# A change to a kernel

A Trainium2 kernel in Tile for eight cores. Each change is traced through the code before it is run; then its result is given, and at the end why.

## The inputs

From the reference program:

~~~python
D_MODEL = 1024
BATCH = 1
SEQ = 512
DEPTH = 1
N_META = 16
CHUNK = 128
PAD = CHUNK - N_META
RET_HEADS = 4
RET_DK = D_MODEL // RET_HEADS
RET_DV = 2 * RET_DK
SB_HEADS = D_MODEL // 64
SB_DH = 64
D_FF = -(-8 * D_MODEL // (3 * 256)) * 256
ROPE_BASE = 10000.0
NORM_EPS = 1e-6
GN_EPS = 1e-5
PROJ_SPLIT = (
    RET_HEADS * RET_DK,
    RET_HEADS * RET_DK,
    RET_HEADS * RET_DV,
    RET_HEADS * RET_DV,
    SB_HEADS * SB_DH,
    SB_HEADS * SB_DH,
    SB_HEADS * SB_DH,
    D_MODEL,
    D_MODEL,
)
PROJ_WIDTH = sum(PROJ_SPLIT)
kernel_name = "hybrid_retention_stickbreaking_block"
_drawn_inputs = setup_float32
def setup_float32(seed: int = 0) -> dict:
    key = jax.random.key(0)
    ks = jax.random.split(key, 12)
    f32 = jnp.float32
    nrm = lambda k, shape, fan: jax.random.normal(k, shape, f32) * (fan ** -0.5)
    gain = lambda k: 1.0 + 0.02 * jax.random.normal(k, (DEPTH, D_MODEL), f32)
    return {
        "x": jax.random.normal(ks[0], (BATCH, SEQ, D_MODEL), f32),
        "meta_tokens": jax.random.normal(ks[1], (N_META, D_MODEL), f32),
        "w_in": nrm(ks[2], (DEPTH, D_MODEL, PROJ_WIDTH), D_MODEL),
        "w_ret_out": nrm(ks[3], (DEPTH, RET_HEADS * RET_DV, D_MODEL), RET_HEADS * RET_DV),
        "w_sb_out": nrm(ks[4], (DEPTH, SB_HEADS * SB_DH, D_MODEL), SB_HEADS * SB_DH),
        "w_out": nrm(ks[5], (DEPTH, D_MODEL, D_MODEL), D_MODEL),
        "w_ffn_in": nrm(ks[6], (DEPTH, D_MODEL, 2 * D_FF), D_MODEL),
        "w_ffn_out": nrm(ks[7], (DEPTH, D_FF, D_MODEL), D_FF),
        "norm_mix_pre": gain(ks[8]),
        "norm_mix_post": gain(ks[9]),
        "norm_ffn_pre": gain(ks[10]),
        "norm_ffn_post": gain(ks[11]),
    }
def setup_float32(seed=0):
    import zlib
    import numpy as np
    out = dict(_drawn_inputs(seed))
    spreads = {}
    factors = {'norm_mix_post': 3.466, 'norm_ffn_pre': 3.518, 'norm_ffn_post': 4.904}
    for name, (base, spread) in spreads.items():
        noise = np.random.default_rng([zlib.crc32(name.encode()), seed]).standard_normal(out[name].shape)
        drawn = base * np.exp(spread * noise) if base else spread * noise
        out[name] = __import__('jax').numpy.asarray(drawn.astype(out[name].dtype))
    for name, factor in factors.items():
        out[name] = (out[name] * factor).astype(out[name].dtype)
    return out
def setup_inputs():
    return {k: jnp.asarray(v).astype(jnp.bfloat16) for k, v in setup_float32(0).items()}
~~~

## The kernel

This version passes the check below.

~~~python
import numpy as np
import ml_dtypes
from concourse import mybir, bass
from concourse.libnrt import PhysicalAddress, get_dma_mask_from_physical, logical_to_physical_core_id
AF = mybir.ActivationFunctionType
ALU = mybir.AluOpType
BF = mybir.dt.bfloat16
F32 = mybir.dt.float32
ALL = [list(range(8))]
NEG = -1.0e30
def input_shard_spec():
    return {}
def _tables():
    bf = ml_dtypes.bfloat16
    half = 128
    inv = 10000.0 ** (-np.arange(half, dtype=np.float64) / half)
    pos = np.concatenate([np.arange(512) + 16, np.arange(16)]).astype(np.float64)
    ang = inv[:, None] * pos[None, :]
    rot = np.concatenate([np.cos(ang), np.sin(ang)], axis=1)
    decay = np.zeros((4, 128, 1024))
    s = np.arange(128)[:, None].astype(np.float64)
    t = np.arange(512)[None, :].astype(np.float64)
    for h in range(4):
        lg = np.log1p(-(2.0 ** (-5.0 - h)))
        decay[h, :, :512] = np.where(t >= s, np.exp(lg * np.maximum(t - s, 0)), 0.0) / 16.0
        decay[h, :16, 512:] = np.exp(lg * (16 + t - s[:16])) / 16.0
    i = np.arange(128)
    ident = np.eye(128)
    tri = -(i[:, None] >= i[None, :]).astype(np.float64)
    ones = -np.ones((128, 128))
    mask = np.where(i[:, None] >= i[None, :], NEG, 0.0)
    quad = (i[:, None] % 32 == i[None, :] % 32).astype(np.float64)
    sel = np.zeros((128, 256))
    for a in range(2):
        for q in range(4):
            sel[4 * a + q, 128 * a + 32 * q:128 * a + 32 * q + 32] = 1.0
    pair = (i[:, None] % 64 == i[None, :] % 64).astype(np.float64)
    seg = lambda n: np.concatenate([np.full((n, 16), v) for v in (1, 0, 2, 0)], axis=1)
    trim = np.zeros((128, 64))
    trim[0:16, 0:16] = trim[32:48, 32:48] = tri[:16, :16]
    mats = np.concatenate([ident, tri, ones, mask, trim, -1.0 * (seg(128) == 1), -1.0 * (seg(128) == 2), np.zeros((128, 64)), pair, quad, sel], axis=1)
    return rot.astype(bf), decay.astype(bf), mats.astype(bf)
def kernel(tc, ins, outs):
    nc = tc.nc
    rot_np, decay_np, mats_np = _tables()
    rot_d = nc.inline_tensor(rot_np, name="rot_tab")
    decay_d = nc.inline_tensor(decay_np, name="decay_tab")
    mats_d = nc.inline_tensor(mats_np, name="mats_tab")
    pid = nc.sync.partition_id()
    head = pid // 2
    x, meta = ins["x"], ins["meta_tokens"]
    w_in = ins["w_in"]
    import contextlib
    with contextlib.ExitStack() as es:
        es.enter_context(tc.manual_schedule(engines={mybir.EngineType.PE, mybir.EngineType.Activation, mybir.EngineType.DVE, mybir.EngineType.Pool, mybir.EngineType.SP}))
        pool = es.enter_context(tc.sbuf_pool(name="sb", bufs=1))
        ps = es.enter_context(tc.psum_pool(name="ps", bufs=8))
        tags = {"scr": "kq", "xown": "xm", "th": "w_sq", "yc": "w_sk", "sgo": "w_sv", "kraw": "td", "sbr": "ysT", "gt": "td",
                "h2T": "wz", "xs": "t0", "xbuf": "t0", "h2allB": "t4", "w_qk": "t4", "w_fo1": "w_ro", "w_fo2": "w_so", "scr2": "hnT", "w_f": "spaT", "rallA": "t6", "rallB": "t7",
                "r1": "t6", "r2": "t7", "actA": "r3", "krc": "tb", "qrc": "tb", "krs": "tc", "qrs": "tc", "ysnd": "rot",
                "diag": "tb", "trawA": "skT", "trawB": "grawA", "rbA": "tc", "rbB": "qr"}
        def T(shape, dt, name):
            return pool.tile(shape, dt, name=name, tag=tags.get(name, name))
        def P(shape=(128, 512), dt=F32):
            return ps.tile(list(shape), dt, name="bank", tag="bank")
        load = nc.sync.dma_start
        def after(ld, other):
            tc.add_manual_dep(ld.ins, other.ins.name, mybir.DependencyInfo(mybir.DependencyClass.Sync, mybir.DependencyReason.DATA), reason="load after exchange")
        mats = T([128, 10, 128], BF, "mats")
        xs = T([128, 4, 1024], BF, "xs")
        load(out=xs[:, 0, :], in_=x[0, 0:128, :])
        nc.scalar.dma_start(out=mats[:, 0, :], in_=mats_d[:, 0:128])
        for c in range(1, 4):
            load(out=xs[:, c, :], in_=x[0, 128 * c:128 * (c + 1), :])
        xm = T([48, 1024], BF, "xm")
        nc.gpsimd.memset(xm[:], 0.0)
        nc.scalar.dma_start(out=xm[0:16, :], in_=meta[:, :])
        nc.scalar.dma_start(out=xm[32:48, :], in_=meta[:, :])
        ident, tri, nones, mask = (mats[:, i, :] for i in range(4))
        qsel = [mats[:8, 8 + a, :] for a in range(2)]
        trim = mats[:64, 4, 0:64]
        nonem = (mats[:, 4, 64:128], mats[:, 5, 0:64])
        gpre = T([128, 8], BF, "gpre")
        nc.scalar.dma_start(out=gpre[:], in_=ins["norm_mix_pre"][0, :].rearrange("(k p) -> p k", p=128))
        def wload(name, col0, n, mult):
            t = T([128, 8, n], BF, name)
            load(out=t[:], in_=w_in[0, :, bass.ds(mult * n + col0, n)].rearrange("(k p) c -> p k c", p=128))
            return t
        w_sq = T([128, 8, 128], BF, "w_sq")
        for a in range(2):
            load(out=w_sq[:, 4 * a:4 * a + 4, :], in_=w_in[0, 512 * a:512 * a + 512, bass.ds(pid * 128 + 6144, 128)].rearrange("(k p) c -> p k c", p=128))
        w_sk = wload("w_sk", 7168, 128, pid)
        load(out=mats[:, 1:10, :], in_=mats_d[:, 128:1280].rearrange("p (a b) -> p a b", a=9))
        w_sv = wload("w_sv", 8192, 128, pid)
        w_qk = T([128, 8, 256], BF, "w_qk")
        load(out=w_qk[:], in_=w_in[0, :, bass.ds((pid + 1) % 2 * 1024 + head * 256, 256)].rearrange("(k p) c -> p k c", p=128))
        rot = T([128, 2, 528], BF, "rot")
        load(out=rot[:], in_=rot_d[:, :].rearrange("p (a t) -> p a t", a=2))
        w_rv = wload("w_rv", 2048, 256, pid)
        dec = T([128, 2, 512], BF, "dec")
        load(out=dec[:], in_=decay_d[bass.ds(head, 1), :, :].rearrange("o p (a t) -> p (o a) t", a=2))
        w_rg = wload("w_rg", 4096, 256, pid)
        w_g = T([128, 8, 256], BF, "w_g")
        load(out=w_g[:], in_=w_in[0, :, bass.ds(pid % 2 * 1024 + pid // 2 * 256 + 9216, 256)].rearrange("(k p) c -> p k c", p=128))
        xown = T([64, 1024], BF, "xown")
        for a in range(2):
            load(out=xown[32 * a:32 * a + 32, :], in_=x[0, bass.ds(pid * 32 + 256 * a, 32), :])
        grow = T([8, 256], BF, "grow")
        load(out=grow[0:4, :], in_=ins["norm_mix_post"][0, :].rearrange("(q c) -> q c", q=4))
        load(out=grow[4:8, :], in_=ins["norm_ffn_post"][0, :].rearrange("(q c) -> q c", q=4))
        gffn = T([128, 8], BF, "gffn")
        load(out=gffn[:], in_=ins["norm_ffn_pre"][0, :].rearrange("(k p) -> p k", p=128))
        wz = T([128, 512], BF, "wz")
        nc.vector.memset(wz[:], 0.0)
        def warm(n):
            b = P()
            for i in range(n):
                nc.tensor.matmul(b[:], lhsT=wz[:, 0:128], rhs=wz[:], start=i == 0, stop=i == n - 1)
        warm(8)
        nhalf = T([128, 8], F32, "nhalf")
        nc.gpsimd.memset(nhalf[:], -0.5)
        hnT = T([128, 8, 560], BF, "hnT")
        junk = T([128, 1024], BF, "junk")
        junk2 = T([128, 1024], BF, "junk2")
        gpf = T([128, 8], F32, "gpf")
        nc.vector.tensor_copy(gpf[:], gpre[:])
        tiny = T([128, 1], F32, "tiny")
        nc.gpsimd.memset(tiny[:], 0.0)
        nc.scalar.activation(tiny[:], tiny[:], AF.Softplus)
        ssq = T([128, 5], F32, "ssq")
        nc.gpsimd.memset(ssq[:], 1.0)
        identf = T([128, 128], F32, "identf")
        pts = [P((128, 2, 512), BF) for _ in range(4)]
        ptm = P((128, 8, 48), BF)
        def square(eng, src, p, c):
            if eng == "a":
                nc.scalar.activation(junk[:p], src, AF.Square, accum_out=ssq[:p, c:c + 1])
            else:
                nc.vector.scalar_tensor_tensor(junk2[:p], src, 1.0, src, op0=ALU.mult, op1=ALU.mult, accum_out=ssq[:p, c:c + 1])
        for c in range(4):
            for k in range(8):
                nc.tensor.transpose(pts[k // 2][:, k % 2, 128 * c:128 * c + 128], xs[:, c, 128 * k:128 * k + 128], ident)
        for k in range(8):
            nc.tensor.transpose(ptm[:, k, :], xm[:, 128 * k:128 * k + 128], ident[:48, :48])
        square("a", xs[:, 0, :], 128, 0)
        square("d", xs[:, 1, :], 128, 1)
        square("a", xs[:, 2, :], 128, 2)
        for k in range(8):
            if k % 2 == 0:
                nc.scalar.activation(hnT[:, k, 0:512], pts[k // 2][:, k % 2, :], AF.Copy, scale=gpf[:, k:k + 1])
            else:
                nc.vector.tensor_scalar(hnT[:, k, 0:512], pts[k // 2][:, k % 2, :], gpf[:, k:k + 1], None, op0=ALU.mult)
        square("d", xs[:, 3, :], 128, 3)
        square("a", xm[:], 48, 4)
        nc.vector.tensor_tensor(hnT[:, :, 512:560], ptm[:], gpre[:].unsqueeze(2).to_broadcast([128, 8, 48]), op=ALU.mult)
        nc.gpsimd.tensor_copy(identf[:], ident)
        quadm = T([128, 128], F32, "quadm")
        nc.gpsimd.tensor_copy(quadm[:], mats[:, 7, :])
        ms5 = T([128, 5], F32, "ms5")
        rs5 = T([128, 5], F32, "rs5")
        rsq = T([128, 5], F32, "rsq")
        nc.vector.tensor_scalar(ms5[:], ssq[:], 1.0 / 1024, 1e-6, op0=ALU.mult, op1=ALU.add)
        nc.gpsimd.tensor_tensor(rs5[:], ms5[:], nhalf[:, 0:5], op=ALU.pow)
        def projT(w, lo, with_meta=False):
            b = P()
            for k in range(8):
                nc.tensor.matmul(b[:], lhsT=w[:, k, lo:lo + 128], rhs=hnT[:, k, 0:512], start=k == 0, stop=k == 7)
            m = None
            if with_meta:
                m = P((128, 16))
                for k in range(8):
                    nc.tensor.matmul(m[:], lhsT=w[:, k, lo:lo + 128], rhs=hnT[:, k, 512:528], start=k == 0, stop=k == 7)
            return b, m
        def vproj(w, n, mm):
            per = 512 // n
            out = []
            for g in range(4 // per):
                b = P((128, per, n))
                for i in range(per):
                    c = g * per + i
                    for k in range(8):
                        nc.tensor.matmul(b[:, i, :], lhsT=hnT[:, k, 128 * c:128 * c + 128], rhs=w[:, k, :], start=k == 0, stop=k == 7)
                out.append(b)
            m = P((mm, n))
            for k in range(8):
                nc.tensor.matmul(m[:], lhsT=hnT[:, k, 512:512 + mm], rhs=w[:, k, :], start=k == 0, stop=k == 7)
            return out, m
        def halfproj(w, a):
            b = P((128, 2, 256))
            for e in range(2):
                for k in range(8):
                    nc.tensor.matmul(b[:, e, :], lhsT=w[:, k, 128 * e:128 * e + 128], rhs=hnT[:, k, 256 * a:256 * a + 256], start=k == 0, stop=k == 7)
            return b
        sent = {}
        def exchange(cc, n, dst, src, **pattern):
            sent[n] = cc, cc.remote_dma_broadcast_einops(dst, src, remote_sem=cc.sems[int(n[1:])], **pattern), dst
            return cc.last_trigger
        def receive(*ns):
            for n in ns:
                cc, i, dst = sent[n]
                cc.wait_inc(cc.sems[int(n[1:])], i, acquire=[dst])
        A2A = dict(rearrange="R p e S f -> S p R e f")
        own2 = lambda t: t.rearrange("p e (s f) -> p e s f", s=8)
        ysall = T([128, 8, 2, 32], BF, "ysall")
        gall = [T([128, 8, 2, 32], BF, "gall" + n) for n in "AB"]
        yall = [T([128, 8, 2, 32], BF, "yall" + n) for n in "AB"]
        tall = [T([128, 8, 2, 32], BF, "tall" + n) for n in "AB"]
        kq = T([128, 2, 1056], BF, "kq")
        cm1 = tc.collective(replica_groups=ALL, shared_outs=[t[:] for t in [ysall, yall[0], tall[0], gall[0]]] + [kq[:, 1, :]], sems=5)
        cc1 = cm1.__enter__()
        bq, _ = projT(w_sq, 0)
        rsb = T([128, 512], F32, "rsb")
        br = P()
        bk, m = projT(w_sk, 0, True)
        (bv,), msv = vproj(w_sv, 128, 48)
        for c in range(4):
            nc.tensor.matmul(br[:, 128 * c:128 * c + 128], lhsT=rs5[:, c:c + 1].to_broadcast([128, 128]), rhs=identf[:], start=True, stop=True)
        brm = P((128, 16))
        nc.tensor.matmul(brm[:], lhsT=rs5[:16, 4:5].to_broadcast([16, 128]), rhs=identf[:16, :16], start=True, stop=True)
        nc.scalar.activation(rsb[:], br[:], AF.Copy)
        rsbm = T([128, 16], F32, "rsbm")
        nc.scalar.activation(rsbm[:], brm[:], AF.Copy)
        nc.vector.tensor_tensor(rsq[:], rs5[:], rs5[:], op=ALU.mult)
        sqT = T([128, 512], BF, "sqT")
        nc.vector.scalar_tensor_tensor(sqT[:], bq[:], 0.125, rsb[:], op0=ALU.mult, op1=ALU.mult)
        skT = T([128, 512], BF, "skT")
        nc.vector.tensor_tensor(skT[:], bk[:], rsb[:], op=ALU.mult)
        skm = T([128, 64], BF, "skm")
        nc.gpsimd.memset(skm[:], 0.0)
        for h in range(2):
            nc.vector.tensor_tensor(skm[64 * h:64 * h + 64, 32 * h:32 * h + 16], m[64 * h:64 * h + 64, :], rsbm[64 * h:64 * h + 64, :], op=ALU.mult)
        sv = T([128, 5, 128], BF, "sv")
        nc.gpsimd.memset(sv[:, 0, :], 0.0)
        for c in range(4):
            nc.vector.tensor_scalar(sv[:, 1 + c, :], bv[:, c, :], rs5[:, c:c + 1], None, op0=ALU.mult)
        for h in range(2):
            nc.vector.tensor_scalar(sv[32 * h:32 * h + 16, 0, 64 * h:64 * h + 64], msv[32 * h:32 * h + 16, 64 * h:64 * h + 64], rs5[32 * h:32 * h + 16, 4:5], None, op0=ALU.mult)
        kraw = T([128, 2, 528], BF, "kraw")
        for i in range(2):
            b, m = projT(w_qk, 128 * i, True)
            nc.scalar.activation(kraw[:, i, 0:512], b[:], AF.Copy)
            nc.vector.tensor_copy(kraw[:, i, 512:528], m[:])
        tcos = T([128, 2, 528], BF, "krc")
        tsin = T([128, 2, 528], BF, "krs")
        own = kq[:, 0, :].rearrange("p (a t) -> p a t", a=2)
        kr = T([128, 2, 640], BF, "kr")
        qr = T([128, 2, 512], BF, "qr")
        nc.gpsimd.memset(kr[:, :, 528:640], 0.0)
        nc.vector.tensor_tensor(tcos[:], kraw[:], rot[:, 0:1, :].to_broadcast([128, 2, 528]), op=ALU.mult)
        nc.vector.tensor_tensor(tsin[:], kraw[:], rot[:, 1:2, :].to_broadcast([128, 2, 528]), op=ALU.mult)
        nc.vector.tensor_tensor(own[:, 0, :], tcos[:, 0, :], tsin[:, 1, :], op=ALU.subtract)
        rotated = nc.vector.tensor_tensor(own[:, 1, :], tcos[:, 1, :], tsin[:, 0, :], op=ALU.add)
        def phys(arm, r):
            return logical_to_physical_core_id(arm.logical - arm.logical % 8 + r, arm.node_id_4, trn_type="TRN2")
        def send(cc, n, arm, r, src, dst):
            pd = phys(arm, r)
            mask = get_dma_mask_from_physical(arm.pa.phys, pd)
            pa = PhysicalAddress.from_phys(pd)
            cc.remote_dma_fused([bass.RemoteDMATransfer(dma_engine_mask=mask, src=bass.Src(src), dst=bass.Dst(dst, rid=pa.rid, pnc=pa.pnc, write_sem=cc.sems[n].sem))])
        def lanes(arm, r, to):
            return bin(get_dma_mask_from_physical(phys(arm, r), phys(arm, to))).count("1")
        for arm in tc.SwitchCoreId([mybir.EngineType.Pool]):
            me = arm.logical % 8
            send(cc1, 1, arm, me ^ 1, kq[:, 0, :], kq[:, 1, :])
            cc1.wait_inc(cc1.sems[1], lanes(arm, me ^ 1, me), acquire=[kq[:, 1, :]])
        w_ro = T([128, 16, 1024], BF, "w_ro")
        w_so = T([128, 8, 1024], BF, "w_so")
        w_o = T([128, 8, 1024], BF, "w_o")
        w_fo = [T([128, 8, 1024], BF, "w_fo0")]
        wf = ins["w_ffn_out"][0].rearrange("(r q) c -> q r c", q=352)
        def rows(t, src, k0, n=4):
            return load(out=t[:, k0:k0 + n, :], in_=src[0, 128 * k0:128 * (k0 + n), :].rearrange("(k p) c -> p k c", p=128))
        vpid = nc.vector.partition_id()
        def kq_select():
            nc.vector.tensor_copy(kr[:, :, 0:528], kq[:, bass.ds(vpid % 2, 1), :].rearrange("p o (a t) -> p (o a) t", a=2))
            nc.vector.tensor_copy(qr[:], kq[:, bass.ds((vpid + 1) % 2, 1), :].rearrange("p o (a t) -> p (o a) t", a=2)[:, :, 0:512])
        def q0(j):
            return max(j - 1, 0) * 128
        def nrow(j):
            return 16 if j == 0 else 128
        banks = [[(0, 1, 0)], [(1, 1, 0)], [(0, 2, 0), (0, 4, 384)], [(1, 2, 0), (1, 4, 384)], [(0, 3, 0)], [(1, 3, 0)]]
        where = {(h, j): (i, lo) for i, bk in enumerate(banks) for h, j, lo in bk}
        wide = [512, 512, 512, 512, 256, 256]
        spaT = T([128, 14, 512], BF, "spaT")
        sp, aT = spaT[:, 0:7, :], spaT[:, 7:14, :]
        def view(t, h, j, lo, hi):
            i, c = where[h, j]
            return t[:, i, c + lo - q0(j):c + hi - q0(j)]
        def zmm(group, tiles, final):
            todo = [(t, e) for t, i in zip(tiles, group) for e in banks[i]]
            todo.sort(key=lambda te: te[1][2])
            for t, (h, j, lo) in todo:
                n = 512 - q0(j)
                k0 = 128 * (j - 1)
                nc.tensor.matmul(t[:, lo:lo + n], lhsT=skT[64 * h:64 * h + 64, k0:k0 + 128], rhs=sqT[64 * h:64 * h + 64, q0(j):512], start=lo == 0, stop=False)
            for t, (h, j, lo) in todo:
                nc.tensor.matmul(t[:, lo:lo + 128], lhsT=ident, rhs=mask, start=False, stop=final and (lo > 0 or j != 2))
        def soft(group):
            tiles = [P() for _ in group]
            zmm(group, tiles, True)
            for t, i in zip(tiles, group):
                nc.scalar.activation(sp[:, i, 0:wide[i]], t[:, 0:wide[i]], AF.Softplus)
        def zmeta(stop):
            t = P()
            nc.tensor.matmul(t[:64, :], lhsT=skm[:], rhs=sqT[:], start=True, stop=stop)
            return t
        soft((0, 1, 2, 3, 4, 5))
        t = zmeta(True)
        nc.scalar.activation(sp[:64, 6, :], t[:64, :], AF.Softplus)
        nc.scalar.activation(tiny[:], tiny[:], AF.Exp)
        r3 = T([128, 2, 512], BF, "r3")
        r2 = T([128, 2, 512], BF, "r2")
        r1 = T([128, 2, 512], BF, "r1")
        for h in range(2):
            for dst, j, src in ((r3, 3, None), (r2, 2, r3), (r1, 1, r2)):
                a0, a1 = q0(j), q0(j) + 128
                nc.vector.tensor_copy(dst[:, h, a0:a1], view(sp, h, j, a0, a1))
                other = view(sp, h, 4, 384, 512) if src is None else src[:, h, a1:512]
                nc.vector.tensor_tensor(dst[:, h, a1:512], view(sp, h, j, a1, 512), other, op=ALU.add)
        def attn(group):
            tiles = [P() for _ in group]
            zmm(group, tiles, False)
            for t, i in zip(tiles, group):
                for h, j, lo in banks[i]:
                    n = 512 - q0(j)
                    nc.tensor.matmul(t[:, lo:lo + n], lhsT=tri, rhs=sp[:, i, lo:lo + n], start=False, stop=j == 4)
                    if j < 4:
                        src, t0 = {1: (r2, 128), 2: (r3, 256), 3: (None, 384)}[j]
                        rhs = view(sp, h, 4, 384, 512) if src is None else src[:, h, t0:512]
                        nc.tensor.matmul(t[:, lo + t0 - q0(j):lo + n], lhsT=nones, rhs=rhs, start=False, stop=j != 2)
                nc.scalar.activation(aT[:, i, 0:wide[i]], t[:, 0:wide[i]], AF.Exp)
        def attn_meta():
            t = zmeta(False)
            nc.tensor.matmul(t[:64, :], lhsT=trim, rhs=sp[:64, 6, :], start=False, stop=False)
            for h in range(2):
                nc.tensor.matmul(t[:64, :], lhsT=nonem[h], rhs=r1[:, h, :], start=False, stop=h == 1)
            nc.scalar.activation(aT[:64, 6, :], t[:64, :], AF.Exp)
        marks = {}
        xo = T([128, 2, 256], BF, "xo")
        gmf = T([128, 2, 256], BF, "gmf")
        gmp, gfp = gmf[:, 0, :], gmf[:, 1, :]
        sso = T([64, 1], F32, "sso")
        mso, rso, rsh, r2n = (T([128, 2], F32, n) for n in ("mso", "rso", "rsh", "r2n"))
        sso2 = T([64, 2], F32, "sso2")
        nc.gpsimd.memset(sso2[:], 0.0)
        csum = T([128, 2], F32, "csum")
        def own_norm():
            nc.vector.scalar_tensor_tensor(junk2[:64, :], xown[:], 1.0, xown[:], op0=ALU.mult, op1=ALU.mult, accum_out=sso[:])
            for a in range(2):
                nc.vector.tensor_copy(sso2[32 * a:32 * a + 32, a:a + 1], sso[32 * a:32 * a + 32])
            bo = P((128, 2))
            nc.tensor.matmul(bo[:], lhsT=quadm[:64, :], rhs=sso2[:], start=True, stop=True)
            nc.vector.tensor_scalar(csum[:], bo[:], 1024e-6, None, op0=ALU.add)
            nc.vector.tensor_scalar(mso[:], csum[:], 1.0 / 1024, None, op0=ALU.mult)
            nc.gpsimd.tensor_tensor(rso[:], mso[:], nhalf[:, 0:2], op=ALU.pow)
            nc.vector.tensor_scalar(rsh[:], rso[:], 0.5, None, op0=ALU.mult)
            nc.vector.scalar_tensor_tensor(r2n[:], rso[:], -1.0 / 512, rso[:], op0=ALU.mult, op1=ALU.mult)
        def own_rows():
            bx = P((128, 2, 256))
            for a in range(2):
                for q in range(4):
                    nc.tensor.matmul(bx[32 * q:32 * q + 32, a, :], lhsT=ident[:64, 32 * a:32 * a + 32], rhs=xown[:, 256 * q:256 * q + 256], start=True, stop=True, tile_position=(0, 32 * q))
            bgain = P((128, 2, 256))
            for a in range(2):
                nc.tensor.matmul(bgain[:, a, :], lhsT=qsel[a], rhs=grow[:], start=True, stop=True)
            nc.scalar.activation(xo[:], bx[:], AF.Copy)
            nc.scalar.activation(gmf[:], bgain[:], AF.Copy)
        rv = T([128, 5, 256], BF, "rv")
        nc.gpsimd.memset(rv[:, 0, :], 0.0)
        def rv_meta():
            m = P((16, 256))
            for k in range(8):
                nc.tensor.matmul(m[:], lhsT=hnT[:, k, 512:528], rhs=w_rv[:, k, :], start=k == 0, stop=k == 7)
            nc.scalar.activation(rv[:16, 0, :], m[:], AF.Copy)
        def rv_mm(b, c, ks=range(8)):
            for k in ks:
                nc.tensor.matmul(b[:, c % 2, :], lhsT=hnT[:, k, 128 * c:128 * c + 128], rhs=w_rv[:, k, :], start=k == 0, stop=k == 7)
        def rv_copy(a, b):
            nc.scalar.activation(rv[:, 1 + 2 * a:3 + 2 * a, :], b[:], AF.Copy)
        graw = [T([128, 2, 256], BF, "graw" + n) for n in "AB"]
        th = T([128, 2, 512], BF, "th")
        sgo = T([128, 2, 512], BF, "sgo")
        rsh_b = lambda a: rsb[:, 256 * a:256 * a + 256].unsqueeze(1).to_broadcast([128, 2, 256])
        def gate_send(a, b):
            marks['g', a] = nc.vector.tensor_tensor(graw[a][:], b[:], rsh_b(a), op=ALU.mult)
            return exchange(*((cc2, "b8") if a else (cc1, "a0")), gall[a][:], own2(graw[a][:]), **A2A)
        def gate_own(a):
            g = gall[a][:].rearrange("p r e f -> p (r e f)")
            nc.scalar.activation(th[:, a, :], g, AF.Tanh, scale=0.5)
            marks['go', a] = nc.vector.scalar_tensor_tensor(sgo[:, a, :], th[:, a, :], 1.0, g, op0=ALU.add, op1=ALU.mult)
        traw = [T([128, 2, 256], BF, "traw" + n) for n in "AB"]
        gt = T([128, 2, 256], F32, "gt")
        def merge_gate(a, b):
            nc.vector.tensor_tensor(gt[:], b[:], rsh_b(a), op=ALU.mult)
            marks["t", a] = nc.scalar.activation(traw[a][:], gt[:], AF.Tanh, scale=0.5)
            return exchange(*((cc2, "b7") if a else (cc1, "a2")), tall[a][:], own2(traw[a][:]), **A2A)
        sc = T([128, 5, 512], BF, "sc")
        parts = {0: [[(0, 0, 256), (1, 0, 256)], [(2, 128, 256)]],
                 1: [[(0, 256, 512), (1, 256, 512)], [(2, 256, 512), (3, 256, 512)], [(4, 384, 512)]]}
        ysnd = T([128, 2, 2, 256], BF, "ysnd")
        def scores_mm(a):
            for part in parts[a]:
                bank = P()
                lo = 0
                for j, t0, t1 in part:
                    k0 = 512 if j == 0 else 128 * (j - 1)
                    for i in range(2):
                        nc.tensor.matmul(bank[:, lo:lo + t1 - t0], lhsT=kr[:, i, k0:k0 + 128], rhs=qr[:, i, t0:t1], start=i == 0, stop=i == 1)
                    lo += t1 - t0
                yield part, bank
        def scores(a, banks):
            for part, bank in banks:
                lo = 0
                for j, t0, t1 in part:
                    n = t1 - t0
                    d = dec[:, 1, t0:t1] if j == 0 else dec[:, 0, t0 - q0(j):t1 - q0(j)]
                    marks['s', a] = nc.vector.scalar_tensor_tensor(sc[:, j, t0:t1], bank[:, lo:lo + n], rsq[:, (j + 4) % 5:(j + 4) % 5 + 1], d, op0=ALU.mult, op1=ALU.mult)
                    lo += n
        def ret_out(a):
            bank = P((128, 2, 256))
            js = [(j, t0, t1) for part in parts[a] for j, t0, t1 in part]
            for e in range(2):
                for j, t0, t1 in js:
                    nc.tensor.matmul(bank[:, e, t0 - 256 * a:t1 - 256 * a], lhsT=rv[:, j, 128 * e:128 * e + 128], rhs=sc[:, j, t0:t1], start=j == 0, stop=j == js[-1][0])
            marks['y', a] = nc.scalar.activation(ysnd[:, a], bank[:], AF.Copy)
            return exchange(*((cc2, "b6") if a else (cc1, "a3")), yall[a][:], own2(ysnd[:, a]), **A2A)
        yc = T([128, 2, 512], BF, "yc")
        uT = T([128, 2, 16, 32], BF, "uT")
        v4 = T([128, 2], F32, "v4")
        rs1 = T([128, 2], F32, "rs1")
        rsm = T([128, 2, 4], F32, "rsm")
        mask4 = T([128, 4], F32, "mask4")
        nc.vector.tensor_reduce(mask4[:], ident.rearrange("p (h f) -> p h f", h=4), op=ALU.add, axis=mybir.AxisListType.X)
        rs4 = T([128, 2, 4], F32, "rs4")
        diag = T([128, 2, 4, 128], BF, "diag")
        def mean(a):
            b = P((128, 4, 32))
            yv = yall[a][:].rearrange("p (h r) e f -> p h (r e) f", r=2)
            for i in range(4):
                nc.tensor.matmul(b[:], lhsT=nones, rhs=yv[:, :, i, :], start=i == 0, stop=i == 3)
            return b
        def center(a, b):
            yv = yall[a][:].rearrange("p (h r) e f -> p h (r e) f", r=2)
            sq = th[:, a, :].rearrange("p (i h f) -> p h i f", i=4, h=4)
            for h in range(4):
                y = yc[:, a, 128 * h:128 * h + 128].rearrange("p (i f) -> p i f", i=4)
                nc.vector.scalar_tensor_tensor(y, b[:, h:h + 1, :].to_broadcast([128, 4, 32]), 1.0 / 512, yv[:, h], op0=ALU.mult, op1=ALU.add)
                nc.scalar.activation(sq[:, h], y, AF.Square)
            nc.vector.tensor_tensor(uT[:, a].rearrange("p k f -> p (k f)"), yc[:, a, :], sgo[:, a, :], op=ALU.mult)
        def deviation(a):
            b = P((128, 1))
            for i in range(4):
                nc.tensor.matmul(b[:], lhsT=th[:, a, 128 * i:128 * i + 128], rhs=nones[:, 0:1], start=i == 0, stop=i == 3)
            nc.vector.tensor_scalar(v4[:, a:a + 1], b[:], r2n[:, a:a + 1], 1e-5, op0=ALU.mult, op1=ALU.add)
            nc.gpsimd.tensor_tensor(rs1[:, a:a + 1], v4[:, a:a + 1], nhalf[:, 0:1], op=ALU.pow)
        def diagonals(a):
            nc.vector.tensor_scalar(rsm[:, a, :], mask4[:], rs1[:, a:a + 1], rsh[:, a:a + 1], op0=ALU.mult, op1=ALU.mult)
            b = P((128, 4))
            nc.tensor.matmul(b[:], lhsT=quadm[:], rhs=rsm[:, a, :], start=True, stop=True)
            nc.vector.tensor_copy(rs4[:, a, :], b[:])
            for h in range(4):
                nc.vector.tensor_scalar(diag[:, a, h, :], ident, rs4[:, a, h:h + 1], None, op0=ALU.mult)
        def ro(a, between=None):
            rb = T([128, 4, 256], BF, "rb" + "AB"[a])
            for g in range(2):
                b = P((128, 2, 256))
                for k in range(8 * g, 8 * g + 8):
                    for q in range(4):
                        nc.tensor.matmul(b[32 * q:32 * q + 32, k // 4 % 2, :], lhsT=uT[:, a, k, :], rhs=w_ro[:, k, 256 * q:256 * q + 256],
                                         start=k % 4 == 0, stop=k % 4 == 3, tile_position=(0, 32 * q))
                if g == 0 and between:
                    between()
                marks['rb', a] = nc.scalar.activation(rb[:, 2 * g:2 * g + 2, :], b[:], AF.Copy)
            return rb
        sbr = T([128, 2, 256], BF, "sbr")
        def sb_out(a):
            b = P((128, 256))
            for k in range(8):
                for q in range(4):
                    nc.tensor.matmul(b[32 * q:32 * q + 32, :], lhsT=ysall[:, k, a, :], rhs=w_so[:, k, 256 * q:256 * q + 256], start=k == 0, stop=k == 7, tile_position=(0, 32 * q))
            nc.scalar.activation(sbr[:, a, :], b[:], AF.Copy)
        def gated(dst, gate, a, pt):
            for j in range(2):
                nc.vector.scalar_tensor_tensor(dst.rearrange("p (q j) t -> p j q t", j=2)[:, j], tall[a][:, gate:8:2, j, :], 1.0,
                                               pt[:, j, :].rearrange("p (q t) -> p q t", q=4), op0=ALU.add, op1=ALU.mult)
        def scr_k(i):
            return scr[:, i, :].rearrange("p (k t) -> p k t", t=32)
        def sb_T(a):
            pt = P((128, 2, 128), BF)
            for j in range(2):
                nc.tensor.transpose(pt[:, j, :], sbr[:, a, 128 * j:128 * j + 128], ident)
            return pt
        def ro_T(a, rb):
            pt = P((128, 2, 128))
            for j in range(2):
                for h in range(4):
                    nc.tensor.matmul(pt[:, j, :], lhsT=rb[:, h, 128 * j:128 * j + 128], rhs=diag[:, a, h, :], start=h == 0, stop=h == 3)
            return pt
        def merge(a, pr, pb):
            gated(scr_k(2 + a), 0, a, pr)
            gated(scr_k(a), 1, a, pb)
            nc.vector.tensor_tensor(scr_k(4 + a), scr_k(2 + a), scr_k(a), op=ALU.add)
            return scr_k(4 + a)
        def wo(mT):
            b = P((128, 256))
            for k in range(8):
                for q in range(4):
                    nc.tensor.matmul(b[32 * q:32 * q + 32, :], lhsT=mT[:, k, :], rhs=w_o[:, k, 256 * q:256 * q + 256], start=k == 0, stop=k == 7, tile_position=(0, 32 * q))
            return b
        class Half:
            def __init__(self, a):
                self.a, self.n = a, "AB"[a]
                self.st = T([128, 3], F32, "st" + self.n)
                self.tmp = T([128, 256], F32, "tmp" + self.n)
                self.h1 = T([128, 256], F32, "h1" + self.n)
                self.sm = [T([128, 1], F32, f"sm{i}{self.n}") for i in range(7)]
            def sums(self, b):
                nc.scalar.activation(junk[:, 0:256], b[:], AF.Square, accum_out=self.st[:, 0:1])
                nc.vector.tensor_tensor(self.tmp[:], b[:], gmp, op=ALU.mult)
                nc.scalar.activation(junk[:, 256:512], self.tmp[:], AF.Square, accum_out=self.st[:, 1:2])
                nc.vector.scalar_tensor_tensor(junk2[:, 0:256], self.tmp[:], 2.0, xo[:, self.a, :], op0=ALU.mult, op1=ALU.mult, accum_out=self.st[:, 2:3])
            def quad(self):
                self.q = P((128, 3))
                nc.tensor.matmul(self.q[:], lhsT=quadm[:], rhs=self.st[:], start=True, stop=True)
            def rstd(self):
                nc.vector.tensor_scalar(self.sm[0][:], self.q[:, 0:1], 1.0 / 1024, 4e-6, op0=ALU.mult, op1=ALU.add)
                nc.gpsimd.tensor_tensor(self.sm[1][:], self.sm[0][:], nhalf[:, 0:1], op=ALU.pow)
            def second(self):
                rs = self.sm[1][:, 0:1]
                nc.vector.tensor_copy(self.sm[6][:], self.q[:, 2:3])
                nc.vector.scalar_tensor_tensor(self.sm[2][:], self.q[:, 1:2], rs, self.sm[6][:], op0=ALU.mult, op1=ALU.add)
                nc.vector.scalar_tensor_tensor(self.sm[3][:], self.sm[2][:], rs, csum[:, self.a:self.a + 1], op0=ALU.mult, op1=ALU.add)
                nc.vector.tensor_scalar(self.sm[4][:], self.sm[3][:], 1.0 / 1024, 1e-6, op0=ALU.mult, op1=ALU.max)
                nc.gpsimd.tensor_tensor(self.sm[5][:], self.sm[4][:], nhalf[:, 0:1], op=ALU.pow)
                nc.vector.scalar_tensor_tensor(self.h1[:], self.tmp[:], rs, xo[:, self.a, :], op0=ALU.mult, op1=ALU.add)
            def normed(self):
                self.hn = scr[:, 6 + self.a, :]
                nc.vector.tensor_scalar(self.hn, self.h1[:], self.sm[5][:, 0:1], None, op0=ALU.mult)
            def spread(self):
                pt = P((128, 2, 128), BF)
                for j in range(2):
                    nc.tensor.transpose(pt[:, j, :], self.hn[:, 128 * j:128 * j + 128], ident)
                h2T = h2Ts[:, self.a, :].rearrange("p (k t) -> p k t", t=32)
                for j in range(2):
                    nc.vector.tensor_tensor(h2T.rearrange("p (q j) t -> p j q t", j=2)[:, j], pt[:, j, :].rearrange("p (q t) -> p q t", q=4),
                                            gffn[:].rearrange("p (q j) -> p j q", j=2)[:, j].unsqueeze(2).to_broadcast([128, 4, 32]), op=ALU.mult)
                return exchange(cc2, f"b{self.a}", h2all[self.a], h2T, repeat="R p k f -> S p R k f")
            def ffn_mm(self, b3, ws=(0, 1)):
                if b3 == 0 and ws[0] == 0:
                    self.act = T([128, 3, 256], BF, "act" + self.n)
                    self.tha, self.sa = scr2[:, 4 + 3 * self.a:7 + 3 * self.a, :], scr2[:, 10 + 3 * self.a:13 + 3 * self.a, :]
                    nc.gpsimd.memset(self.act[96:128, 2, :], 0.0)
                n = 128 if b3 < 2 else 96
                if ws[0] == 0:
                    self.bank = P((128, 2, 256))
                b = self.bank
                for i in ws:
                    w = (w_fa, w_fb)[i]
                    for k in range(8):
                        nc.tensor.matmul(b[:n, i, :], lhsT=w[:, k, 128 * b3:128 * b3 + n], rhs=h2all[self.a][:, :, k, :], start=k == 0, stop=k == 7)
            def ffn_act(self, b3):
                n, b = (128 if b3 < 2 else 96), self.bank
                nc.scalar.activation(self.tha[:n, b3, :], b[:n, 0, :], AF.Tanh, scale=0.5)
                nc.vector.scalar_tensor_tensor(self.sa[:n, b3, :], self.tha[:n, b3, :], 1.0, b[:n, 0, :], op0=ALU.add, op1=ALU.mult)
                nc.vector.tensor_tensor(self.act[:n, b3, :], self.sa[:n, b3, :], b[:n, 1, :], op=ALU.mult)
                av = self.act[:].rearrange("p b (s f) -> p b s f", s=8)
                if b3 == 1:
                    return exchange(cc2, f"b{2 + self.a}", aall[self.a][0], av[:, 0:2], rearrange="R p b S f -> S p R b f")
                if b3 == 2:
                    return exchange(cc2, f"b{9 + self.a}", aall[self.a][1], av[:, 2], rearrange="R p S f -> S p R f")
            def ffn_out(self, b3s):
                if 0 in b3s:
                    self.fo = P((128, 256))
                for b3 in b3s:
                    n = 128 if b3 < 2 else 96
                    for r in range(8):
                        for q in range(4):
                            nc.tensor.matmul(self.fo[32 * q:32 * q + 32, :], lhsT=(aall[self.a][0][:n, r, b3, :] if b3 < 2 else aall[self.a][1][:n, r, :]), rhs=w_fo[b3][:n, r, 256 * q:256 * q + 256],
                                             start=r == 0 and b3 == 0, stop=r == 7 and b3 == 2, tile_position=(0, 32 * q))
            def last_sums(self):
                nc.scalar.activation(junk[:, 0:256], self.fo[:], AF.Square, accum_out=self.st[:, 0:1])
                nc.vector.tensor_tensor(self.tmp[:], self.fo[:], gfp, op=ALU.mult)
            def last(self):
                self.q = P((128, 1))
                nc.tensor.matmul(self.q[:], lhsT=quadm[:], rhs=self.st[:, 0:1], start=True, stop=True)
                self.rstd()
                res = scr2[:, 2 + self.a, :]
                nc.vector.scalar_tensor_tensor(res, self.tmp[:], self.sm[1][:, 0:1], self.h1[:], op0=ALU.mult, op1=ALU.add)
                return exchange(cc2, f"b{4 + self.a}", rall[self.a], res, repeat="R p f -> S p R f")
            def store(self, other=None):
                ov = outs[0][0].rearrange("(a r t) (q c) -> a q t r c", a=2, t=32, q=4)[self.a]
                for q in range(4):
                    d = load(out=ov[q], in_=rall[self.a][32 * q:32 * q + 32, :, :])
                    if other is not None:
                        after(d, other)
        gA = gate_send(0, halfproj(w_rg, 0))
        wro = ins["w_ret_out"]
        rows(w_ro, wro, 0)
        rows(w_ro, wro, 4)
        after(rows(w_ro, wro, 8), rotated)
        after(rows(w_ro, wro, 12), marks['g', 0])
        rv_meta()
        b = P((128, 2, 256))
        rv_mm(b, 0)
        rv_mm(b, 1)
        rv_copy(0, b)
        kq_select()
        scores(0, list(scores_mm(0)))
        after(rows(w_so, ins["w_sb_out"], 0), marks['s', 0])
        attn((0, 1, 2, 3))
        yA = ret_out(0)
        after(rows(w_so, ins["w_sb_out"], 4), marks['y', 0])
        attn((4, 5))
        attn_meta()
        own_norm()
        scores(1, list(scores_mm(1)))
        own_rows()
        yb = P()
        nc.tensor.matmul(yb[:], lhsT=sv[:64, 0, :], rhs=aT[:64, 6, :], start=True, stop=False)
        for j in (1, 2, 3, 4):
            for h in range(2):
                nc.tensor.matmul(yb[64 * h:64 * h + 64, q0(j):512], lhsT=sv[:, j, 64 * h:64 * h + 64],
                                 rhs=view(aT, h, j, q0(j), 512), start=False, stop=j == 4)
        ysT = T([128, 2, 256], BF, "ysT")
        marks['ys'] = nc.vector.tensor_copy(ysT[:].rearrange("p a t -> p (a t)"), yb[:])
        ys_sent = exchange(cc1, "a4", ysall[:], own2(ysT[:]), **A2A)
        after(rows(w_o, ins["w_out"], 0), marks['ys'])
        receive("a0")
        gate_own(0)
        receive("a3")
        yc_bank = mean(0)
        b = halfproj(w_g, 0)
        center(0, yc_bank)
        tA = merge_gate(0, b)
        w_f = T([128, 2, 8, 352], BF, "w_f")
        w_fa, w_fb = w_f[:, 0], w_f[:, 1]
        wfl = lambda w, c: load(out=w, in_=ins["w_ffn_in"][0, :, bass.ds(pid * 352 + c, 352)].rearrange("(k p) c -> p k c", p=128))
        after(rows(w_o, ins["w_out"], 4), marks['t', 0])
        deviation(0)
        rbA = ro(0)
        after(wfl(w_fa, 0), marks['rb', 0])
        receive("a4", "a2")
        cm1.__exit__(None, None, None)
        sb_out(0)
        diagonals(0)
        scr = T([128, 8, 256], BF, "scr")
        prA = ro_T(0, rbA)
        pbA = sb_T(0)
        gb_ = halfproj(w_rg, 1)
        xbuf = T([128, 3584], BF, "xbuf")
        part = lambda lo, n, r: xbuf[:, lo:lo + n].rearrange(r, r=8, f=32)
        h2all = [part(0, 2048, "p (r k f) -> p r k f"), T([128, 8, 8, 32], BF, "h2allB")[:]]
        aall = [(part(2048 + 768 * a, 512, "p (r b f) -> p r b f"), part(2560 + 768 * a, 256, "p (r f) -> p r f")) for a in range(2)]
        rall = [T([128, 8, 256], BF, "rall" + n)[:] for n in "AB"]
        cm2 = tc.collective(replica_groups=ALL, shared_outs=h2all + [t for p in aall for t in p] + rall + [yall[1][:], tall[1][:], gall[1][:]], sems=11)
        cc2 = cm2.__enter__()
        mA = merge(0, prA, pbA)
        gB = gate_send(1, gb_)
        after(wfl(w_fb, 2816), marks['g', 1])
        after(load(out=w_fo[0][:, 0:2, :], in_=wf[0:128, 0:2, :]), marks['g', 1])
        wA = wo(mA)
        A, B = Half(0), Half(1)
        A.sums(wA)
        b = P((128, 2, 256))
        rv_mm(b, 2)
        rv_mm(b, 3, range(3))
        A.quad()
        rv_mm(b, 3, range(3, 8))
        rv_copy(1, b)
        A.rstd()
        A.second()
        receive("b8")
        yB = ret_out(1)
        A.normed()
        h2Ts = T([128, 2, 256], BF, "h2T")
        hA = A.spread()
        gate_own(1)
        after(load(out=w_fo[0][:, 2:5, :], in_=wf[0:128, 2:5, :]), hA)
        b = halfproj(w_g, 1)
        receive("b6")
        yc_bank = mean(1)
        sb_out(1)
        center(1, yc_bank)
        rbB = ro(1, lambda: deviation(1))
        tB = merge_gate(1, b)
        after(load(out=w_fo[0][:, 5:8, :], in_=wf[0:128, 5:8, :]), marks['rb', 1])
        diagonals(1)
        scr2 = T([128, 16, 256], BF, "scr2")
        receive("b0")
        A.ffn_mm(0)
        pbB = sb_T(1)
        prB = ro_T(1, rbB)
        A.ffn_act(0)
        receive("b7")
        mB = merge(1, prB, pbB)
        A.ffn_mm(1, (0,))
        wB = wo(mB)
        A.ffn_mm(1, (1,))
        B.sums(wB)
        aA = A.ffn_act(1)
        A.ffn_mm(2, (0,))
        B.quad()
        B.rstd()
        A.ffn_mm(2, (1,))
        B.second()
        B.normed()
        A.ffn_act(2)
        hB = B.spread()
        w_fo.append(T([128, 8, 1024], BF, "w_fo1"))
        w_fo.append(T([128, 8, 1024], BF, "w_fo2"))
        wfo = lambda i, r0, n, k: load(out=w_fo[i][:n, k:k + 4], in_=wf[r0:r0 + n, k:k + 4])
        wfo(1, 128, 128, 0)
        after(wfo(1, 128, 128, 4), aA)
        after(wfo(2, 256, 96, 0), hB)
        wfo(2, 256, 96, 4)
        receive("b2")
        A.ffn_out(range(2))
        receive("b1")
        for b3 in range(3):
            B.ffn_mm(b3)
            B.ffn_act(b3)
        receive("b9")
        A.ffn_out((2,))
        A.last_sums()
        receive("b3")
        B.ffn_out(range(2))
        A.last()
        receive("b10")
        B.ffn_out((2,))
        B.last_sums()
        B.last()
        receive("b4", "b5")
        cm2.__exit__(None, None, None)
        A.store()
        B.store()
~~~

## The check

Each version is built for the chip and then run in the instruction-level simulator with its race detector on. The run must end, and the outputs must be finite and agree with the reference within bounds. A version can fail by a data race, a semaphore race, a deadlock, NaN or inf, wrong values, a read of memory that it has not written, or a refusal by the build. The simulator fills memory that was never written with NaN and refuses most reads of bytes that still belong to an earlier tile. Tile gives a tile its slot at its first write; tiles of one tag take their slots in the order in which the code first writes them, while other ready work may be reordered; a deadlock over slots is found when the kernel is built.

## Change 1, to the kernel above

~~~diff
--- before.py
+++ after.py
@@ -185,9 +185,9 @@
             for k in range(8):
                 nc.tensor.matmul(m[:], lhsT=hnT[:, k, 512:512 + mm], rhs=w[:, k, :], start=k == 0, stop=k == 7)
             return out, m
-        def halfproj(w, a):
-            b = P((128, 2, 256))
-            for e in range(2):
+        def halfproj(w, a, es=(0, 1), b=None):
+            b = P((128, 2, 256)) if b is None else b
+            for e in es:
                 for k in range(8):
                     nc.tensor.matmul(b[:, e, :], lhsT=w[:, k, 128 * e:128 * e + 128], rhs=hnT[:, k, 256 * a:256 * a + 256], start=k == 0, stop=k == 7)
             return b
@@ -545,21 +545,22 @@
                     nc.vector.tensor_tensor(h2T.rearrange("p (q j) t -> p j q t", j=2)[:, j], pt[:, j, :].rearrange("p (q t) -> p q t", q=4),
                                             gffn[:].rearrange("p (q j) -> p j q", j=2)[:, j].unsqueeze(2).to_broadcast([128, 4, 32]), op=ALU.mult)
                 return exchange(cc2, f"b{self.a}", h2all[self.a], h2T, repeat="R p k f -> S p R k f")
-            def ffn_mm(self, b3, ws=(0, 1)):
-                if b3 == 0 and ws[0] == 0:
+            def ffn_mm(self, b3, ws=(0, 1), ks=range(8)):
+                first = ws[0] == 0 and ks[0] == 0
+                if b3 == 0 and first:
                     self.act = T([128, 3, 256], BF, "act" + self.n)
                     self.tha, self.sa = scr2[:, 4 + 3 * self.a:7 + 3 * self.a, :], scr2[:, 10 + 3 * self.a:13 + 3 * self.a, :]
                     nc.gpsimd.memset(self.act[96:128, 2, :], 0.0)
                 n = 128 if b3 < 2 else 96
-                if ws[0] == 0:
-                    self.bank = P((128, 2, 256))
-                b = self.bank
+                if first:
+                    self.banks = {**getattr(self, "banks", {}), b3: P((128, 2, 256))}
+                b = self.banks[b3]
                 for i in ws:
                     w = (w_fa, w_fb)[i]
-                    for k in range(8):
+                    for k in ks:
                         nc.tensor.matmul(b[:n, i, :], lhsT=w[:, k, 128 * b3:128 * b3 + n], rhs=h2all[self.a][:, :, k, :], start=k == 0, stop=k == 7)
             def ffn_act(self, b3):
-                n, b = (128 if b3 < 2 else 96), self.bank
+                n, b = (128 if b3 < 2 else 96), self.banks.pop(b3)
                 nc.scalar.activation(self.tha[:n, b3, :], b[:n, 0, :], AF.Tanh, scale=0.5)
                 nc.vector.scalar_tensor_tensor(self.sa[:n, b3, :], self.tha[:n, b3, :], 1.0, b[:n, 0, :], op0=ALU.add, op1=ALU.mult)
                 nc.vector.tensor_tensor(self.act[:n, b3, :], self.sa[:n, b3, :], b[:n, 1, :], op=ALU.mult)
@@ -584,9 +585,14 @@
                 self.q = P((128, 1))
                 nc.tensor.matmul(self.q[:], lhsT=quadm[:], rhs=self.st[:, 0:1], start=True, stop=True)
                 self.rstd()
-                res = scr2[:, 2 + self.a, :]
-                nc.vector.scalar_tensor_tensor(res, self.tmp[:], self.sm[1][:, 0:1], self.h1[:], op0=ALU.mult, op1=ALU.add)
-                return exchange(cc2, f"b{4 + self.a}", rall[self.a], res, repeat="R p f -> S p R f")
+                own = rall[self.a]
+                nc.vector.scalar_tensor_tensor(own[:, 0, :], self.tmp[:], self.sm[1][:, 0:1], self.h1[:], op0=ALU.mult, op1=ALU.add)
+                for arm in tc.SwitchCoreId([mybir.EngineType.Pool]):
+                    me = arm.logical % 8
+                    if me:
+                        send(cc2, 4 + self.a, arm, 0, own[:, 0, :], own[:, me, :])
+                    else:
+                        cc2.wait_inc(cc2.sems[4 + self.a], sum(lanes(arm, r, 0) for r in range(1, 8)), acquire=[own[:, 1:8, :]])
             def store(self, other=None):
                 ov = outs[0][0].rearrange("(a r t) (q c) -> a q t r c", a=2, t=32, q=4)[self.a]
                 for q in range(4):
@@ -646,21 +652,24 @@
         scr = T([128, 8, 256], BF, "scr")
         prA = ro_T(0, rbA)
         pbA = sb_T(0)
-        gb_ = halfproj(w_rg, 1)
+        gb_ = halfproj(w_rg, 1, (0,))
         xbuf = T([128, 3584], BF, "xbuf")
         part = lambda lo, n, r: xbuf[:, lo:lo + n].rearrange(r, r=8, f=32)
         h2all = [part(0, 2048, "p (r k f) -> p r k f"), T([128, 8, 8, 32], BF, "h2allB")[:]]
         aall = [(part(2048 + 768 * a, 512, "p (r b f) -> p r b f"), part(2560 + 768 * a, 256, "p (r f) -> p r f")) for a in range(2)]
         rall = [T([128, 8, 256], BF, "rall" + n)[:] for n in "AB"]
+        for t in rall:
+            nc.gpsimd.memset(t[:, 1:8, :], 0.0)
         cm2 = tc.collective(replica_groups=ALL, shared_outs=h2all + [t for p in aall for t in p] + rall + [yall[1][:], tall[1][:], gall[1][:]], sems=11)
         cc2 = cm2.__enter__()
         mA = merge(0, prA, pbA)
+        wA = wo(mA)
+        halfproj(w_rg, 1, (1,), gb_)
+        A, B = Half(0), Half(1)
+        A.sums(wA)
         gB = gate_send(1, gb_)
         after(wfl(w_fb, 2816), marks['g', 1])
         after(load(out=w_fo[0][:, 0:2, :], in_=wf[0:128, 0:2, :]), marks['g', 1])
-        wA = wo(mA)
-        A, B = Half(0), Half(1)
-        A.sums(wA)
         b = P((128, 2, 256))
         rv_mm(b, 2)
         rv_mm(b, 3, range(3))
@@ -681,36 +690,39 @@
         yc_bank = mean(1)
         sb_out(1)
         center(1, yc_bank)
+        tB = merge_gate(1, b)
         rbB = ro(1, lambda: deviation(1))
-        tB = merge_gate(1, b)
         after(load(out=w_fo[0][:, 5:8, :], in_=wf[0:128, 5:8, :]), marks['rb', 1])
         diagonals(1)
         scr2 = T([128, 16, 256], BF, "scr2")
         receive("b0")
-        A.ffn_mm(0)
+        A.ffn_mm(0, (0,))
         pbB = sb_T(1)
         prB = ro_T(1, rbB)
-        A.ffn_act(0)
+        A.ffn_mm(0, (1,))
         receive("b7")
         mB = merge(1, prB, pbB)
+        A.ffn_act(0)
         A.ffn_mm(1, (0,))
         wB = wo(mB)
+        B.sums(wB)
         A.ffn_mm(1, (1,))
-        B.sums(wB)
+        A.ffn_mm(2, (0,), range(2))
+        B.quad()
+        A.ffn_mm(2, (0,), range(2, 8))
+        B.rstd()
         aA = A.ffn_act(1)
-        A.ffn_mm(2, (0,))
-        B.quad()
-        B.rstd()
         A.ffn_mm(2, (1,))
         B.second()
         B.normed()
+        hB = B.spread()
         A.ffn_act(2)
-        hB = B.spread()
         w_fo.append(T([128, 8, 1024], BF, "w_fo1"))
         w_fo.append(T([128, 8, 1024], BF, "w_fo2"))
-        wfo = lambda i, r0, n, k: load(out=w_fo[i][:n, k:k + 4], in_=wf[r0:r0 + n, k:k + 4])
+        wfo = lambda i, r0, n, k, m=4: load(out=w_fo[i][:n, k:k + m], in_=wf[r0:r0 + n, k:k + m])
         wfo(1, 128, 128, 0)
-        after(wfo(1, 128, 128, 4), aA)
+        wfo(1, 128, 128, 4, 2)
+        after(wfo(1, 128, 128, 6, 2), aA)
         after(wfo(2, 256, 96, 0), hB)
         wfo(2, 256, 96, 4)
         receive("b2")
@@ -729,7 +741,6 @@
         B.ffn_out((2,))
         B.last_sums()
         B.last()
-        receive("b4", "b5")
         cm2.__exit__(None, None, None)
         A.store()
         B.store()
~~~

### Trace

1. Hunks in order.
 - `halfproj` gains `es` and `b`, so one PSUM bank can be filled in two calls.
 - `ffn_mm` gains `ks`, and `self.bank` becomes the dictionary `self.banks`, popped in `ffn_act`.
 - `last` writes `rall[a][:, 0, :]` and sends it to core 0 only, on semaphores 4 and 5.
 - `gb_` is split around `merge(0)` and `wo(mA)`. `rall` rows 1 to 7 (tags t6, t7) are zeroed. `A.sums` moves before `gate_send(1)`.
 - `merge_gate(1)` moves before `ro(1)`. `A.ffn_mm`, `B.sums`, `B.quad`, `B.rstd` and `B.spread` are reordered. `wfo` gains `m`.
 - `receive("b4", "b5")` goes.

2. `halfproj(w_rg, 1, (0,))` allocates `gb_` and fills `b[:, 0, :]`, k=0 starting and k=7 stopping. The later call `(1,), gb_` starts at `b[:, 1, :]`, columns 256 to 511 of the same 2 KiB bank. Does its k=0 start damage the first half? The Trainium skill on PSUM says `first_mm` clears the bits of the whole bank but not its data. Half 0 is already finished, so only its bits go and its sums stay. `gate_send(1, gb_)` reads after both halves, and nothing overwrites `hnT` or `w_rg` in between: `scr2`, which takes hnT's tag, is written only later.

3. `ffn_mm`, A half.
 - `ffn_mm(0, (0,))`: `first` is true, so `banks={0: bank}`. `ffn_mm(0, (1,))`: `ws[0]` is 1, so the same bank is used, after half 0 stopped. `ffn_act(0)` pops it.
 - `ffn_mm(1, (0,))` allocates, `(1,)` completes.
 - `ffn_mm(2, (0,), range(2))` allocates banks[2] with k=0 starting. `B.quad` writes another bank. `range(2, 8)` has `ks[0]`=2, so there is no new bank, start is false for k=2 to 7, and stop comes at 7. No start hits banks[2] between the two pieces, so the group accumulates properly. `(1,)` follows.
 - `ffn_act(1)` pops 1 and `ffn_act(2)` pops 2. For B each `ffn_mm(b3)` has both ws and full ks, followed at once by its act. Keys match at every pop.

4. Could eight banks run out? Around gb_: gb_, wA, rv `b`, A.q, ret_out, the spread pt, halfproj, mean, then the sb_out bank, eight after gb_. gb_ is last read in `gate_send(1)`, before the rv bank is even opened. Later: bank0, pbB, prB, bank1, wB, bank2, B.q, the spread pt, then B's first ffn bank, eight after bank0, which `ffn_act(0)` released before bank1. At most about five are live (bank1, bank2, wB, B.q and a transpose). Neither a rotating nor a free-pool allocator meets a cycle here.

5. `merge_gate(1, b)` before `ro(1)`. It reads `b`, complete since before `mean(1)`, and writes `gt`, `traw[1]` (tag grawA) and sends b7. grawA's first tenant was read by the a0 exchange, inside the first collective, which has exited. `deviation(1)` still reads `th[:, 1]`, written in `center(1)`. `rbB` takes tag qr, whose last reader is `scores(1)`. No first-write order within a tag is inverted.

6. `A.ffn_act(0)` after `merge(1)`: scr2's first write is its Tanh row, and hnT's last readers (`halfproj(w_g, 1)`, earlier) precede it. `merge(1)` uses `scr`, a different tile. `B.sums(wB)` follows `wo(mB)`, and `B.quad` follows it. `B.rstd` reads `self.q[:, 0:1]` after the matmul. `hB` is assigned before `after(wfo(2, ...), hB)`, and `aA` before its use. Rows 4:6 and 6:8 of `w_fo[1]` together cover the old 4:8.

7. Do the two exchanges that trade places block each other? `hB` (b1) now leaves before b9. Receives run b2, b1, b9, b3, b10, and every core triggers b0, b7, b2, b1, b9 before waiting on the matching later ones. aA (b2) now follows `B.rstd`, whose chain needs b7; b7 was triggered earlier on every core. No cycle.

8. The `rall` memset: `t[:, 1:8, :]` on Pool, bf16 in SBUF, legal. Tags t6 and t7 held r1 and r2, last read in `attn` and `attn_meta`, so the slots are free. The memset stands before `tc.collective(...)` and `rall` is in `shared_outs`. Could a peer's row land before the zeros? A peer sends row 4 or 5 only after b0, b2, b9 and their like have been gathered from core 0, and core 0 issues those after the memset on Pool and after entry to the collective. The body of the entry is not printed.

9. The final gather. Core me≠0 writes `own[:, 0, :]` on VectorE, then `send(cc2, 4 + a, arm, 0, own[:, 0, :], own[:, me, :])`. Operands are [128, 256] at source row 0 and destination rows 1 to 7. Core 0's own write is row 0, so no two writers share bytes. The increments: `lanes(arm, r, 0)` counts the mask bits of sender r to core 0, the same mask as `send` computes, as in the passing pair swap. The sum over r=1..7 is every increment to that semaphore, so a partial arrival cannot pass the wait.

10. Does core 0's Pool wait in `A.last` cause a deadlock? While it waits, Pool cannot start B's `rstd`. The other cores need b3 and b9 from core 0 before their `A.last`; core 0 triggered b2, b9, b3 and b10 in `ffn_act`, all earlier on Pool. They finish A without anything further. In B.last the peers need only b10, already sent. It closes.

11. The removed `receive("b4", "b5")`: on core 0 the waits inside the arms replace it, with `acquire=[own[:, 1:8, :]]`. On the others nothing arrives, so sems 4 and 5 stay at zero and no wait exists. Their outgoing DMA only reads row 0, which `store` also only reads.

12. `store` reads all eight rows. Row 0 is written in `last`, rows 1 to 7 by the memset or the peers, so no unwritten byte is read on any core. On core 0, `r` of `ov` equals the sender, with r=0 its own: a complete output. On cores 1 to 7 row 0 holds their own block and the rest is zeros, so their `outs` do not hold the result. Whether the comparison reads those cores' outputs is not among the printed lines; the zeroing fits a design where only core 0's counts.

13. Weighing: PSUM groups, banks, tags and the semaphore sums all close. The riskiest new access is the store of `rall` on core 0, closed by the `wait_inc` over the seven senders. What stays open is the partial output on cores 1 to 7 and the builder's handling of unequal switch arms. The forecast is a pass, with wrong values as the main alternative.

Verdict before the run: it passes the check (chance of passing: 70 in 100).

### Result

The version passed the check.

## Why change 1 passed

A near version read memory that it had not written, or went out of bounds:

~~~text
concourse.bass_interp.WorkerFailure: Worker process crashed during simulation: 1 (exit code 1), 5 (exit code 1), 7 (exit code 1)
Worker 1 raised RuntimeError: Attempt to read data for psum tensor bank_2251 (id: 72) accessed memory that's potentially conflicting with
- bank_2071 (line 65, id: 63)
(The other workers' errors are in this exception's `raised`, and on stderr.)
~~~

From that version to this one:

~~~diff
--- before.py
+++ after.py
@@ -554,6 +554,6 @@
                 n = 128 if b3 < 2 else 96
                 if first:
-                    self.bank = P((128, 2, 256))
-                b = self.bank
+                    self.banks = {**getattr(self, "banks", {}), b3: P((128, 2, 256))}
+                b = self.banks[b3]
                 for i in ws:
                     w = (w_fa, w_fb)[i]
@@ -561,5 +561,5 @@
                         nc.tensor.matmul(b[:n, i, :], lhsT=w[:, k, 128 * b3:128 * b3 + n], rhs=h2all[self.a][:, :, k, :], start=k == 0, stop=k == 7)
             def ffn_act(self, b3):
-                n, b = (128 if b3 < 2 else 96), self.bank
+                n, b = (128 if b3 < 2 else 96), self.banks.pop(b3)
                 nc.scalar.activation(self.tha[:n, b3, :], b[:n, 0, :], AF.Tanh, scale=0.5)
                 nc.vector.scalar_tensor_tensor(self.sa[:n, b3, :], self.tha[:n, b3, :], 1.0, b[:n, 0, :], op0=ALU.add, op1=ALU.mult)
~~~

The easiest break was between `A.ffn_mm(2, (0,), range(2))` and `aA = A.ffn_act(1)`. The reordering opens the bank of `b3` = 2 while that of `b3` = 1 is still unread. `self.banks = {**getattr(self, "banks", {}), b3: P((128, 2, 256))}` keeps both, and `self.banks.pop(b3)` hands `ffn_act(1)` its own.

The near version has one name, `self.bank`, which the call for `b3` = 2 rebinds. `ffn_act(1)` then reads the wrong bank over n = 128 partitions. Only 96 partitions of half 0 have been written there, and half 1 waits for `A.ffn_mm(2, (1,))`, which stands after the act. The unwritten bytes still belong to the slot's former tile, hence the refusal between `bank_2251` and `bank_2071`. The message does not name the instruction; likely it is the Tanh reading `b[:n, 0, :]`, at partitions 96 to 127. The rule comes from the check: most reads of bytes that still belong to an earlier tile are refused.

The gather also holds. Inside core 0's arm, `acquire=[own[:, 1:8, :]]` makes the later stores wait for the seven senders' summed lanes.

On a chip. No chip run of this version is shown, and a pass in the simulator leaves that open.

The trace in hindsight. The forecast was right; step 3 decided it by following the keys to each pop.

False steps:
- Step 4, "B's first ffn bank, eight after bank0": the eighth is `self.fo` of `A.ffn_out(range(2))`; B's bank is ninth. Bank 0 is still free in time.
- Step 8, "A peer sends row 4 or 5": those are semaphores; it sends its row 0 into core 0's row `me`, 1 to 7.
- Step 10, "While it waits, Pool cannot start B's `rstd`": `wait_inc`, as called here in core 0's arm, is a declaration and holds no engine.
- Step 11, "sems 4 and 5 stay at zero and no wait exists": the join pads the other arms to the largest count.

Step 12 left the comparison of cores 1 to 7 open, and step 13 the unequal arms; the pass settles both for the simulator.

To carry over. When a matmul group is hoisted above the consumer of the previous group, check which tile the consumer's handle names at that moment; a single attribute rebound by the new group sends the consumer to a partly written bank.
